# A change to a kernel

A Trainium2 kernel in raw Bass. Each change is traced through the code before it is run; then its result is given, and at the end why.

## The inputs

From the reference program:

~~~python
D_MODEL = 1024
BATCH = 1
SEQ = 256
DEPTH = 2
DEC_BATCH = 8
DEC_SEQ = 4
PAST_LEN = 1024
PAGE_SIZE = 128
HEAD_DIM = 64
MIX_W = D_MODEL
CONV_CH = MIX_W // 4
CONV_WIDTH = 31
ATTN_GROUPS = ((128, 1), (512, 4), (2048, 16))
HEADS_PER_GROUP = (MIX_W - CONV_CH) // 2 // HEAD_DIM // len(ATTN_GROUPS)
ATTN_HEADS = HEADS_PER_GROUP * len(ATTN_GROUPS)
ATTN_W = ATTN_HEADS * HEAD_DIM
ATTN_SCALE = HEAD_DIM ** -0.5
RWKV_HEADS = (MIX_W - CONV_CH - ATTN_W) // HEAD_DIM
RWKV_W = RWKV_HEADS * HEAD_DIM
LORA_DECAY = 64
LORA_AAA = 64
LORA_GATE = 128
LNX_EPS = 64e-5
ROPE_THETA = 10000.0
MEM_TOKENS = 256
XATTN_HEADS = 4
XATTN_HEAD_DIM = D_MODEL // XATTN_HEADS
D_FF = 2816
NORM_EPS = 1e-6
A_COLS = 2 * CONV_CH
B_COLS = 3 * ATTN_W
C_COLS = 3 * RWKV_W + LORA_DECAY + LORA_AAA + LORA_GATE
IN_COLS = A_COLS + B_COLS + C_COLS
F32 = jnp.float32
kernel_name = 'hymba_conv_dilated_rwkv7_macaron_step'
~~~

The reference program's inputs, by name, type and shape:

~~~text
x_prompt: float32 [1, 256, 1024]
x_sample: float32 [8, 4, 1024]
cache_conv: float32 [2, 8, 30, 256]
cache_win1_k: float32 [2, 8, 128, 2, 64]
cache_win1_v: float32 [2, 8, 128, 2, 64]
cache_win2_k: float32 [2, 8, 512, 2, 64]
cache_win2_v: float32 [2, 8, 512, 2, 64]
cache_win3_k: float32 [2, 8, 1024, 2, 64]
cache_win3_v: float32 [2, 8, 1024, 2, 64]
state_shift: float32 [2, 8, 1408]
state_wkv: float32 [2, 8, 6, 64, 64]
cache_mem_k: float32 [2, 8, 256, 4, 256]
cache_mem_v: float32 [2, 8, 256, 4, 256]
mem_prompt: float32 [1, 256, 1024]
ffn1_norm: float32 [2, 1024]
ffn1_w_gate: float32 [2, 1024, 2816]
ffn1_w_up: float32 [2, 1024, 2816]
ffn1_w_down: float32 [2, 2816, 1024]
mix_norm: float32 [2, 1024]
w_in: float32 [2, 1024, 3072]
w_out: float32 [2, 1024, 1024]
conv_w: float32 [2, 31, 256]
conv_b: float32 [2, 256]
conv_ln_g: float32 [2, 256]
conv_ln_b: float32 [2, 256]
rwkv_shift_mix: float32 [2, 1408]
rwkv_w0: float32 [2, 384]
rwkv_w_up: float32 [2, 64, 384]
rwkv_a0: float32 [2, 384]
rwkv_a_up: float32 [2, 64, 384]
rwkv_g_up: float32 [2, 128, 384]
rwkv_k_k: float32 [2, 384]
rwkv_k_a: float32 [2, 384]
rwkv_r_k: float32 [2, 6, 64]
rwkv_lnx_g: float32 [2, 384]
rwkv_lnx_b: float32 [2, 384]
xattn_norm: float32 [2, 1024]
mem_norm: float32 [2, 1024]
xattn_w_q: float32 [2, 1024, 1024]
xattn_w_kv: float32 [2, 1024, 2048]
xattn_w_o: float32 [2, 1024, 1024]
ffn2_norm: float32 [2, 1024]
ffn2_w_gate: float32 [2, 1024, 2816]
ffn2_w_up: float32 [2, 1024, 2816]
ffn2_w_down: float32 [2, 2816, 1024]
final_norm: float32 [1024]
~~~

## The kernel

This version passes the check below. Parts that the changes do not touch are left out, as marked.

~~~python
from contextlib import ExitStack
import numpy as np
import concourse.bass as bass
from concourse import mybir
F32 = mybir.dt.float32
F32R = mybir.dt.float32r
ALU = mybir.AluOpType
ACT = mybir.ActivationFunctionType
AX_X = mybir.AxisListType.X
P = 128
DEPTH, D_MODEL, D_FF = 2, 1024, 2816
TP, DEC_BATCH, DEC_SEQ = 256, 8, 4
TS = DEC_BATCH * DEC_SEQ
T = TP + TS
PAST_LEN = 1024
MEM = 256
KT = D_MODEL // P
# ... lines 18 to 22 left out
G = len(GROUPS)
CACHED = tuple(min(w, PAST_LEN) for w, _ in GROUPS)
# ... lines 25 to 32 left out
K_SEQ = tuple(reversed(range(KT)))
# ... lines 34 to 37 left out
IN_BANKS = tuple((n + 4) % 7 for n in range(7))
# ... lines 39 to 41 left out
NC_TILES = 11
IN_TILES = 24
IN_SEQ = (10, 11, 12, 13, 14, 15, *range(10), *range(16, IN_TILES))
SLAB = 2048
# ... lines 46 to 48 left out
COPY_BEHIND = tuple(("ffn1", _n) for _n in (4, 9, 14)) + tuple(("ffn2", _n) for _n in (3, 8, 13))
EARLY = KT // 2
PRESUM = {"ffn1": KT - 1, "mix": EARLY, "xattn": KT - 1, "ffn2": KT - 1}
# ... lines 52 to 55 left out
STAGES = (("ffn1", 33), ("in", 12), ("wink", 4), ("winv", 4), ("out", 4), ("q", 4), ("kv", 8),
          ("memk", 8), ("memv", 8), ("o", 4), ("ffn2", 33))
UNIT = SLAB // 2
NW = 3
VALUE_ORDER = (4, 5, 0, 1, 2, 3, 6, 7)
CACHES = ("wink", "winv", "memk", "memv")
def read_whole(name, i):
    return name in CACHES or (name == "kv" and i < K_SLABS)
ORDER = [(_name, _i) for _name, _n in STAGES for _i in range(_n)]
# ... lines 65 to 68 left out
for _i, _next in ((3, ("wink", 0)), (2, ("wink", 2)), (1, ("winv", 0)), (0, ("out", 2))):
    ORDER.remove(("kv", _i))
    ORDER.insert(ORDER.index(_next), ("kv", _i))
for _i in range(V_EARLY):
    ORDER.remove(("kv", K_SLABS + _i))
    ORDER.insert(ORDER.index(("q", 0)), ("kv", K_SLABS + _i))
# ... lines 75 to 82 stand in the diff
ORDER += PARKED
SLAB_AT = {key: n for n, key in enumerate(ORDER)}
UNITS, NUNIT, UNIT_OF_SLAB = {}, 0, {}
for _n, (_name, _i) in enumerate(ORDER):
    if not read_whole(_name, _i):
# ... lines 88 to 90 left out
def value_unit(i):
    return UNIT_OF_SLAB[SLAB_AT["kv", K_SLABS + i // 2]] + i % 2
# ... lines 93 to 102 left out
for _name, _n in (("ffn1", 8), ("mix", 8), ("xattn", 8), ("mem", 8), ("ffn2", 8), ("final", 8), ("conv_w", 2 * TAPS),
# ... lines 104 to 109 left out
for _name, _n in (("ident", P), ("ones", P), ("heads", P), ("turn", P), ("cos", T), ("sin", T), ("mask", 2 * G * TP),
                  ("mask_s", G * (P + TS)), ("ident64", HD), ("level1", 2 * HD), ("levels", len(LEVELS) * HD), ("strict", P), ("upper", P),
# ... lines 112 to 114 left out
def constants():
# ... lines 116 to 120 left out
    put("ident", np.eye(P))
# ... lines 122 to 155 left out
    put("ident64", blocks(np.eye(P)))
# ... lines 157 to 176 left out
    def done(self, ins, name=None):
        if ins is not self.last:
            n = 1 + self.left_out
            self.n += n
            ins.then_inc(self.sem, n)
            self.last, self.left_out = ins, 0
        if name is not None and self.recording:
            assert self.at.setdefault(name, self.n) == self.n, name
        return ins
# ... lines 186 to 197 left out
    def value(self, l, name):
        return l * self.total + (self.total + (self.known.get(name, 1) if self.known else 1))
# ... lines 200 to 203 left out
def program(nc, x_in, mem_in, stream, small, consts, conv_hist, wkv_in, copies, outs, known=None):
    (y_out, conv_out, kv_out, shift_out, wkv_p_out, wkv_s_out, memk_out, memv_out) = outs
    known = known or {}
    with ExitStack() as ctx:
# ... lines 208 to 211 left out
        banks8 = ctx.enter_context(nc.psum_tensor("bank", [P, 8, 512], F32))
        bank = [banks8[:, i, :] for i in range(8)]
        slots = sb("slots", [P, NSLOT, SLAB])
# ... lines 215 to 234 left out
        arena = sb("arena", [P, ARENA])
        arena_at = nc.sbuf_base - ARENA * 4
        def c(name, n, rows=P, at=0):
            return con[0:rows, CON[name] + at:CON[name] + at + n]
        ident, ones, heads = c("ident", P), c("ones", P), c("heads", P)
# ... lines 240 to 270 left out
        qx = take(KT, T)
        xq_lo = over("xq_lo", top[0], KT, T)
        pxT = take(4, 2, TP)
        top[0] += KT * T - KT * MEM
        vx = take(2, 4 * MEM)
        oxs = take(256)
        xstat = take(4, 9)
        top[0] = EXTRA_AT - KT * MEM - 24
# ... lines 279 to 285 stand in the diff
        qz_own = qz.rearrange("p k (b c) -> p k b c", b=DEC_BATCH)[:, :, :, 0:DEC_SEQ]
        hm_lo = over("hm_lo", top[0], KT, MEM)
        assert top[0] + KT * MEM <= ARENA
        mem_in_at, mem_sq_at = 17200, 19304
        memx = arena[:, mem_in_at:mem_in_at + KT * MEM].rearrange("p (k t) -> p k t", k=KT)
        mem_sq = arena[:, mem_sq_at:mem_sq_at + KT * MEM].rearrange("p (k t) -> p k t", k=KT)
        pz = qx.rearrange("p k t -> p (k t)")[:, 0:2 * DEC_BATCH * 132].rearrange("p (k c) -> p k c", k=2)
# ... lines 293 to 295 left out
        xs = take(NC_TILES, T)
        qkv = take(3 * G, T)
# ... lines 298 to 317 left out
        k2 = xs[:, C_K:C_K + J, :]
# ... lines 319 to 326 left out
        blocks1 = [xs[:, 0:8, :].rearrange("p c t -> p (c t)")[:, i * HC:(i + 1) * HC] for i in range(6)]
        lab, tm, xm, lo, ym, corner = zip(blocks0, blocks1)
        toks = [tok, h_free[:, J + 1:, :].rearrange("p c t -> p (c t)").rearrange("p (k c) -> p k c", k=3)]
        wkv_s = take(J, DEC_BATCH, HD)
# ... lines 331 to 344 left out
        top[0] = base2
        vtok = tok[:, 0:2, :].rearrange("p c (g d) -> p c g d", g=G)
        vtok_s = tok[:, 2, :].rearrange("p (g d) -> p g d", g=G)
        sp_ = take(2, G * TP)
# ... lines 349 to 354 stand in the diff
        top[0] = astat_at
        astat = take(4, 6)
        def per_chunk(start):
            flat = arena[:, start:start + 2 * 4 * CHUNKS].rearrange("p (e c) -> p e c", e=2)
# ... lines 359 to 370 left out
        tensor_done, vector_done, scalar_done = sem("tensor_done"), sem("vector_done"), sem("scalar_done")
# ... lines 372 to 385 left out
        parked_landed = [sem(f"parked_landed{i}") for i in range(len(PARKED))]
        stored = sem("stored")
        copied = sem("copied")
        TL, VL, SL, PL = (Line(s, known.get(n)) for s, n in ((tensor_done, "t"), (vector_done, "v"), (scalar_done, "s"),
                                                             (pool_done, "p")))
        store_known = known.get("stores", {})
        stores = {}
        def store_value(l, name):
            return l * (16 * NSTORE) + 16 * store_known.get(name, 1)
        block = ctx.enter_context(nc.Block())
        @block.sync
        def _(sp):
            first, gains = CON["turn"], PAR["conv_w"]
            sp.dma_start(slots[:, 0, 0:UNIT], stream[0, 0, :, 0:UNIT]).then_inc(unit_landed, 16)
            sp.dma_start(par_all[:, 0, 0:gains], small[:, 0, 0:gains]).then_inc(par_landed, 16)
            sp.dma_start(x[:, 0:EARLY], x_in[:, 0:EARLY]).then_inc(x_landed[0], 16)
            sp.wait_ge(unit_landed, 16)
            sp.dma_start(x[:, EARLY:], x_in[:, EARLY:]).then_inc(x_landed[1], 16)
            sp.dma_start(slots[:, 0, UNIT:], stream[0, 0, :, UNIT:]).then_inc(slab_landed[0], 16)
            sp.wait_ge(x_landed[0], 16)
            sp.dma_start(con[:, 0:first], consts[:, 0:first]).then_inc(start_landed, 16)
            flat = stream.rearrange("l n p c -> (l n) p c")
            for l in range(DEPTH):
                for n in range(0 if l else 1, NSLAB):
                    held = n - NSLOT if n >= NSLOT else n + NSLOT * (ROUNDS - (n >= REST))
                    line, name = (VL, ("lo", UNIT_OF_SLAB[held] + 1)) if held in UNIT_OF_SLAB else (TL, ("slab", held))
                    sp.wait_ge(line.sem, line.value(l, name) if n >= NSLOT else line.value_before(l, name))
                    sp.dma_start(slots[:, n % NSLOT, :], stream[l, n]).then_inc(slab_landed[n % NSLOT], 16)
                    if l == 0 and n == NSLOT + 4:
                        sp.dma_start(con[:, first:], consts[:, first:]).then_inc(con_landed, 16)
# ... lines 416 to 425 stand in the diff
                        sp.dma_start(dst[l], src[l]).then_inc(copied, 16)
            per = KT // Y_PARTS
            for part in range(Y_PARTS):
                k = slice(part * per, (part + 1) * per)
                sp.wait_ge(vector_done, VL.value(DEPTH - 1, ("final", "h", k.stop - 1)))
                sp.dma_start(y_out[:, k], h[:, k]).then_inc(y_stored, 16)
            sp.wait_ge(copied, 16 * 6 * DEPTH)
            sp.wait_ge(y_stored, 16 * Y_PARTS)
        @block.gpsimd
        def _(pool):
            n_stores = [0]
            def store(dst, src, name):
                pool.dma_start(dst, src).then_inc(stored, 16)
# ... lines 439 to 449 left out
            for l in range(DEPTH):
# ... lines 451 to 497 left out
                PL.done(nc.gpsimd.memset(qbd, 0.0), "q_clear")
# ... lines 499 to 502 left out
                store(kv_out[l], qkv[:, G:3 * G, :], "kv")
                pool.wait_ge(vector_done, VL.value(l, ("state", 1)))
                store(wkv_p_out[l], st, "wkv_p")
                pool.wait_ge(vector_done, VL.value(l, "wkv_s"))
                store(wkv_s_out[l], wkv_s, "wkv_s")
                pool.wait_ge(stored, store_value(l, "wkv_s"))
                pool.wait_ge(vector_done, VL.value(l, "rwkv_out"))
# ... lines 510 to 512 left out
                presum(l, "xattn", PRESUM["xattn"], sqx)
                pool.wait_ge(scalar_done, SL.value(l, ("kx", K_SEQ[-1])))
                store(memk_out[l], kx, "memk")
                pool.wait_ge(scalar_done, SL.value(l, ("vx", 7)))
                pool.wait_ge(tensor_done, TL.value(l, "oxs"))
                store(memv_out[l], vx, "memv")
# ... lines 519 to 521 left out
            pool.wait_ge(stored, 16 * NSTORE * DEPTH)
# ... lines 523 to 556 left out
        def _(pe):
# ... lines 558 to 563 left out
            for l in range(DEPTH):
# ... lines 565 to 569 left out
                def arrived(n):
                    if n >= NSLAB:
                        pe.wait_ge(parked_landed[n - NSLAB], 16 * l + 16)
                        return parked[n - NSLAB]
                    pe.wait_ge(*landed(l, n))
                    return slots[:, n % NSLOT, :]
                def split(u, k):
                    pe.wait_ge(vector_done, VL.value(l, ("lo", u)) if u >= EARLY_UNITS else VL.value(l - 1, ("next", "lo", u)))
                    return tuple(w.rearrange("p (k c) -> p k c", k=k) for w in w_halves(l, u))
# ... lines 579 to 582 left out
                def sum_squares(tag, n=T, squares=sq):
# ... lines 584 to 592 left out
                    TL.done(i, (tag, "ss"))
                def memory_sum():
# ... lines 595 to 599 left out
                    TL.done(mm(bank[7][:, 0:MEM], ones, mem_sq[:, 0, :], start=True, stop=True), ("mem", "ss"))
# ... lines 601 to 638 left out
                def columns(tag, first, tiles, src, src_name, banks, reader, waits_at=0, part=range(KT)):
                    for t in tiles:
                        b = banks[t % len(banks)]
                        if part[0] == 0:
                            claim(b, reader(t))
# ... lines 644 to 649 left out
                        if part[-1] == KT - 1:
                            TL.done(i, ("unit", first + t))
                            TL.done(i, (tag, "cols", t))
# ... lines 653 to 661 left out
                def project_raw(n):
# ... lines 663 to 670 left out
                    TL.done(i, ("in", "cols", n))
# ... lines 672 to 681 left out
                for kind, rows, off, src in ((0, slice(0, 64), 0, tmp[0:64, 0, :]), (1, slice(64, P), 0, xs[64:P, C_LO, :]),
                                             (2, slice(0, P), J * P, xs[:, C_G, :])):
# ... lines 684 to 706 left out
                def vt(j, ct):
                    return xs[:, C_V + j, ct * P:(ct + 1) * P] if ct < 2 else xs[:, C_V + j, TP:T]
# ... lines 709 to 713 left out
                def pair(ct, kind, banks):
                    for hh in range(2):
                        claim(banks[hh], (VL, ("pair", ct, kind, hh)))
                    for j in range(J):
                        for hh in range(2):
                            i = mm(bank[banks[hh]][:, j * P:(j + 1) * P], hh_rows(tile(pair_of[kind][0], j, ct), hh),
                                   hh_rows(tile(pair_of[kind][1], j, ct), hh), start=True, stop=True)
                            if j == J - 1:
                                TL.done(i, ("pair", ct, kind, hh))
                def token_rows(ct, kind, b):
                    claim(b, (SL, ("tok", ct, kind)))
                    for j in range(J):
                        s_ = vt(j, ct) if kind == 2 else tile((b_p, k_p)[kind], j, ct)
                        i = nc.tensor.transpose(bank[b][:, j * P:(j + 1) * P], s_, ident)
# ... lines 728 to 789 left out
                def right_sides(ct):
                    claim(6, (SL, ("r", ct)))
                    pe.wait_ge(scalar_done, SL.value(l, ("tok", ct, 2)))
                    pe.wait_ge(vector_done, VL.value(l, ("pair", ct, 2, 1)))
                    if ct:
                        pe.wait_ge(vector_done, VL.value(l, ("state", 0)))
                    for j in range(J):
                        o = bank[6][:, j * P:(j + 1) * P]
                        if ct:
                            mm(o, tile(a_p, j, ct), st[:, j * P:(j + 1) * P], start=True, stop=False, skip_group_check=True)
                        for hh in range(2):
                            i = mm(o[:, hh * HD:(hh + 1) * HD], lak[:, hh, j * P:(j + 1) * P],
                                   toks[ct][:, 2, j * P + hh * HD:j * P + (hh + 1) * HD], start=ct == 0, stop=True,
                                   skip_group_check=True)
# ... lines 804 to 813 left out
                def outputs_and_state(ct):
# ... lines 815 to 818 left out
                    pe.wait_ge(vector_done, VL.value(l, ("pair", ct, 4, 1)))
                    for j in range(J):
                        o = bank[4][:, j * P:(j + 1) * P]
                        if ct:
                            mm(o, st[:, j * P:(j + 1) * P], tile(r_p, j, ct), start=True, stop=False, skip_group_check=True)
                        for n in range(2):
                            for hh in range(2):
                                s_ = slice(j * P + hh * HD, j * P + (hh + 1) * HD)
                                oo = bank[4][hh * HD:(hh + 1) * HD, j * P:(j + 1) * P]
                                mm(oo, toks[ct][:, 2, s_] if n else um[:, s_], (lrk if n else lrb)[:, hh, j * P:(j + 1) * P],
                                   start=ct == 0 and n == 0, stop=n == 1, skip_group_check=True)
# ... lines 830 to 833 left out
                def turn(i6):
# ... lines 835 to 840 left out
                    i = mm(bank[b][:, 0:T], c("turn", P), qkv[:, i6, :], start=True, stop=True)
                    TL.done(i, ("turn", i6))
                piece = [0]
                def keys_on(n):
                    for _ in range(n):
# ... lines 846 to 848 left out
                        if k == 0:
                            claim(b, (SL, ("kx", t)))
                        if at == 0:
                            pe.wait_ge(scalar_done, SL.value(l, ("mem", "h", k)))
                        w = arrived(SLAB_AT["kv", t // 2]).rearrange("p (o k c) -> p o k c", o=2, k=KT)
                        i = mm(bank[b][:, 0:MEM], w[:, t % 2, k, :], hm[:, k, :], start=k == 0, stop=k == KT - 1)
                        piece[0] += 1
                    if k == KT - 1:
                        TL.done(i, ("k", "cols", t))
                        if t % 2 == 0:
                            TL.done(i, ("slab", SLAB_AT["kv", t // 2]))
# ... lines 860 to 876 left out
                pair(0, 2, (2, 3))
                for m in range(1, len(LEVELS)):
# ... lines 879 to 881 left out
                    if m < 3:
                        pair(0, 2 + m, (2, 3))
# ... lines 884 to 897 left out
                pair(1, 2, (2, 3))
                outputs_and_state(0)
                token_rows(1, 0, 7)
                pair(1, 3, (2, 3))
                pair(1, 4, (0, 1))
# ... lines 903 to 924 left out
                for j in range(J):
                    for n, src in enumerate((b_p, k_p)):
                        i = mm(bank[2][n * TS:(n + 1) * TS, j * P:(j + 1) * P], tile(src, j, 2), ident, start=True, stop=True)
                TL.done(i, ("tok", 2, 0))
                claim(3, (SL, ("tok", 2, 2)))
                for j in range(J):
                    i = mm(bank[3][TS:2 * TS, j * P:(j + 1) * P], vt(j, 2), ident, start=True, stop=True)
# ... lines 932 to 935 left out
                for j in range(J):
                    for b_ in range(DEC_BATCH):
                        col = TP + b_ * DEC_SEQ
                        for hh in range(2):
                            o = 2 * (j * TS + b_ * DEC_SEQ)
                            i = mm(bank[5][hh * HD:(hh + 1) * HD, o:o + 2 * DEC_SEQ].rearrange("p (q t) -> p q t", q=2),
                                   hh_rows(wkv_s[:, j, b_], hh), hh_rows(ar[:, :, j, col:col + DEC_SEQ], hh),
                                   start=j == 0 and b_ == 0, stop=False, skip_group_check=True)
# ... lines 944 to 948 left out
                def value_rows(ct):
                    n, rows = (P, slice(ct * P, (ct + 1) * P)) if ct < 2 else (TS, slice(TP, T))
                    claim(4, (SL, ("vtok", ct)))
                    for g in range(G):
                        i = nc.tensor.transpose(bank[4][0:n, g * P:(g + 1) * P], qkv[:, 2 * G + g, rows], ident)
# ... lines 954 to 986 left out
                for j in range(J):
                    o = bank[6][0:TS, j * P:(j + 1) * P]
                    mm(o, tmp_s[:, j * TS:(j + 1) * TS], ident, start=True, stop=False, skip_group_check=True)
                    for hh in range(2):
                        i = mm(o[:, hh * HD:(hh + 1) * HD], sm[TS:2 * TS, hh, 2, j * TS:(j + 1) * TS],
                               uv2[TS:2 * TS, j * P + hh * HD:j * P + (hh + 1) * HD], start=False, stop=True,
                               skip_group_check=True)
# ... lines 994 to 1007 left out
                for j in range(J):
                    for hh in range(2):
                        s_ = slice(j * P + hh * HD, j * P + (hh + 1) * HD)
                        oo = state_reads(1)[hh * HD:(hh + 1) * HD, j * DEC_BATCH:(j + 1) * DEC_BATCH]
                        i = mm(oo, uv2[0:2 * TS, s_], bt(sm[0:2 * TS, hh, 3, j * TS:(j + 1) * TS]), start=False, stop=True,
                               skip_group_check=True)
# ... lines 1014 to 1062 left out
                def scores(u):
# ... lines 1064 to 1066 left out
                    for g in range(G):
# ... lines 1068 to 1071 left out
                        i = mm(bank[b][:, o:o + n], qkv[r_, g, qt * P:(qt + 1) * P], qkv[r_, G + g, 0:n], start=True, stop=True)
                        if (qt == 1 and g == 1) or g == 2:
                            TL.done(i, ("scores", u, int(g == 2)))
                def turn_probs(u):
                    hh, qt = divmod(u, 2)
                    for kt in range(qt + 1):
                        claim(4 + kt, (SL, ("pT", u, kt)))
                        pe.wait_ge(vector_done, VL.value(l, ("probs", u)))
                        for g in range(G):
                            i = nc.tensor.transpose(bank[4 + kt][:, g * P:(g + 1) * P],
                                                    sp_[:, u % 2, g * (qt + 1) * P + kt * P:g * (qt + 1) * P + (kt + 1) * P], ident)
                        TL.done(i, ("pT", u, kt))
                def apply_probs(u):
                    hh, qt = divmod(u, 2)
                    b = 6
                    claim(b, (SL, ("attn", u)))
                    for g in range(G):
                        for kt in range(qt + 1):
                            pe.wait_ge(scalar_done, SL.value(l, ("pT", u, kt)))
                            i = mm(bank[b][hh * HD:(hh + 1) * HD, g * P:(g + 1) * P], vtok[:, kt, g, hh * HD:(hh + 1) * HD],
# ... lines 1092 to 1097 stand in the diff
                        pe.wait_ge(vector_done, VL.value(l, "q_rows"))
# ... lines 1099 to 1115 stand in the diff
                scores(1)
                conv_spread()
                ln_spread()
                next_states(2)
# ... lines 1120 to 1129 left out
                scores(3)
                apply_probs(1)
                keys_on(2)
                cache_scores(3)
# ... lines 1134 to 1139 stand in the diff
                keys_on(5)
                claim(3, (SL, "psT"))
                claim(4, (SL, "psn"))
                pe.wait_ge(vector_done, VL.value(l, "s_probs"))
                for g in range(G):
                    o = g * (P + TS)
                    i = nc.tensor.transpose(bank[3][:, g * 64:(g + 1) * 64], ss[0:64, o:o + P], ident[0:64, 0:64])
                TL.done(i, "psT")
                for g in range(G):
                    o = g * (P + TS)
                    i = nc.tensor.transpose(bank[4][0:TS, g * 64:(g + 1) * 64], ss[0:64, o + P:o + P + TS], ident[0:64, 0:64])
                TL.done(i, "psn")
                claim(5, (SL, "s_out"))
                pe.wait_ge(scalar_done, SL.value(l, "psn"))
                for g in range(G):
                    mm(bank[5][0:64, g * P:(g + 1) * P], psn[0:TS, g, :], vtok_s[0:TS, g, :], start=g == 0, stop=False,
                       skip_group_check=True)
                pe.wait_ge(scalar_done, SL.value(l, "psT"))
                for pair_ in range(4):
# ... lines 1159 to 1167 stand in the diff
                other_tiles = (0, 1, *range(2 + G, KT))
                def out_part(t, tiles):
                    hi, lo_ = split(UNITS["out"] + t, KT)
                    for k in tiles:
# ... lines 1172 to 1175 left out
                for t in range(NW):
                    claim(t, (VL, ("x_out", t)))
                for t in range(2):
                    out_part(t, other_tiles)
# ... lines 1180 to 1186 stand in the diff
                pe.wait_ge(vector_done, VL.value(l, "attn_lo"))
                for t in range(NW):
                    i = out_part(t, attn_tiles)
                    TL.done(i, ("unit", UNITS["out"] + t))
                    TL.done(i, ("out", "cols", t))
# ... lines 1192 to 1211 left out
                sum_squares("xattn", squares=sqx)
                for n in range(V_EARLY):
                    values(n)
                columns("q", UNITS["q"], range(KT), (xq_hi, xq_lo), lambda k: (VL, ("xattn", "x_lo", k)), range(7),
                        lambda t: (VL, ("qx", t)))
                def sample_scores(b_):
# ... lines 1218 to 1220 left out
                    for half in range(2):
                        for hd in range(4):
                            dt = 2 * hd + half
                            i = mm(bank[4][hd * 32:(hd + 1) * 32, 0:MEM], qz[:, dt, b_ * 32:(b_ + 1) * 32], w[:, dt, :],
                                   start=b_ == 0 and half == 0, stop=b_ == DEC_BATCH - 1 and half == 1, skip_group_check=True)
                    TL.done(i, ("slab", SLAB_AT["memk", b_]))
                    if b_ == DEC_BATCH - 1:
                        TL.done(i, ("xs", 8))
                pe.wait_ge(scalar_done, SL.value(l, ("kx", K_SEQ[-1])))
                for u in range(8):
# ... lines 1231 to 1233 left out
                    pe.wait_ge(vector_done, VL.value(l, ("qx", 2 * hd + 1)))
                    for dt in range(2):
                        i = mm(bank[hd][:, qt * MEM:(qt + 1) * MEM], qx[:, 2 * hd + dt, qt * P:(qt + 1) * P], kx[:, 2 * hd + dt, :],
                               start=dt == 0, stop=dt == 1)
                    TL.done(i, ("xs", u))
# ... lines 1239 to 1245 left out
                def probs_T(u):
# ... lines 1247 to 1249 left out
                    for kt in range(2):
                        i = nc.tensor.transpose(bank[b][:, kt * P:(kt + 1) * P], px[:, u, kt * P:(kt + 1) * P], ident)
                    TL.done(i, ("xpT", u))
                def prompt_half(hd, half):
# ... lines 1254 to 1259 left out
                    for kt in range(2):
                        i = mm(bank[hd][:, half * TP:(half + 1) * TP], vx[:, kt, dt * P:(dt + 1) * P], pxT[:, hd, kt, :],
# ... lines 1262 to 1267 left out
                def sample_values(batches):
                    for b_ in batches:
# ... lines 1270 to 1272 left out
                        w = arrived(SLAB_AT["memv", b_]).rearrange("p (k c) -> p k c", k=2)
                        for kt in range(2):
                            for hd in range(4):
                                i = mm(bank[5][hd * 32:(hd + 1) * 32, 0:256], pz[:, kt, b_ * P + hd * 32:b_ * P + (hd + 1) * 32],
                                       w[:, kt, hd * 256:(hd + 1) * 256], start=b_ == VALUE_ORDER[0] and kt == 0,
                                       stop=b_ == VALUE_ORDER[-1] and kt == 1, skip_group_check=True)
                        TL.done(i, ("slab", SLAB_AT["memv", b_]))
# ... lines 1280 to 1297 left out
                for d in range(2):
                    i = nc.tensor.transpose(bank[4][:, d * P:(d + 1) * P], oxs[:, d * P:(d + 1) * P], ident)
# ... lines 1300 to 1310 left out
            TL.done(i, ("final", "ss"))
        @block.scalar
        def _(act):
# ... lines 1314 to 1317 left out
            def copy(out, in_, name=None):
                return SL.done(nc.scalar.copy(out, in_), name)
# ... lines 1320 to 1344 left out
            for l in range(DEPTH):
# ... lines 1346 to 1357 left out
                def root(tag, rs_, n):
                    SL.done(fn(warm, con[:, CON["ones"]:CON["ones"] + 1], ACT.Sqrt))
                    act.wait_ge(tensor_done, TL.value(l, (tag, "ss")))
# ... lines 1361 to 1433 left out
                SL.done(fn(xs[:, t, 0:TP], f_p[:, t, 1:], ACT.Copy, scale=keep_own[:, t:t + 1]))
                SL.done(fn(bt(xs[:, t, TP:T]), f_s[:, t, :, 1:], ACT.Copy, scale=keep_own[:, t:t + 1]), ("in", t))
                for n in (NW + 4, NW + 5):
                    split(UNITS["in"] + n)
                def project(n):
                    t, b = IN_SEQ[n], IN_BANKS[n % 7] if n < FIRST_LATE else LATE_BANKS[n % 2]
                    act.wait_ge(tensor_done, TL.value(l, ("in", "cols", n)))
                    if t < NC_TILES:
                        copy(f_p[:, t, 1:], bank[b][:, 0:TP])
                        copy(f_s[:, t, :, 1:], bt(bank[b][:, TP:T]))
                        SL.done(fn(xs[:, t, :], bank[b][:, 0:T], ACT.Copy, scale=keep_own[:, t:t + 1]), ("in", t))
                    else:
                        copy(qkv[:, t - 15, :], bank[b][:, 0:T], ("in", t))
# ... lines 1447 to 1449 left out
                act.wait_ge(vector_done, VL.value(l, ("xs", C_G)))
                SL.done(fn(tmp[:, 1, :], xs[:, C_G, :], ACT.Tanh, scale=0.5), "g_tanh")
                SL.done(fn(tmp[0:64, 0, :], xs[0:64, C_LO, :], ACT.Tanh), "lo_tanh")
# ... lines 1453 to 1466 left out
                act.wait_ge(vector_done, VL.value(l, ("xs", C_K + J - 1)))
                if l == 0:
                    act.wait_ge(mem_stored, 16)
                for j in range(J):
                    SL.done(fn(w_c[:, j, :], xs[:, C_K + j, :], ACT.Square, scale=par_all[:, l, PAR["k_k"] + j:PAR["k_k"] + j + 1]),
# ... lines 1472 to 1496 left out
                act.dma_start(wkv_s, wkv_in[l]).then_inc(wkv_landed, 16)
# ... lines 1498 to 1568 left out
                def keys_out(t):
                    act.wait_ge(tensor_done, TL.value(l, ("k", "cols", t)))
                    copy(kx[:, t, :], bank[7 if t != K_SEQ[-1] else 1][:, 0:MEM], ("kx", t))
# ... lines 1572 to 1630 left out
                def turned(u):
                    for kt in range(u % 2 + 1):
                        act.wait_ge(tensor_done, TL.value(l, ("pT", u, kt)))
                        copy(spT[:, u % 2, :, kt, :], bank[4 + kt][:, 0:G * P].rearrange("p (g c) -> p g c", g=G), ("pT", u, kt))
# ... lines 1635 to 1650 left out
                act.wait_ge(vector_done, VL.value(l, "rwkv_out"))
                copy(h_hi[:, 0:2, :], h[:, 0:2, :])
                copy(h_hi[:, 5:5 + J, :], h[:, 5:5 + J, :], "mix_hi")
                attended(0)
                probs(2)
                turned(1)
                attended(1)
# ... lines 1658 to 1663 stand in the diff
                SL.done(fn(ss[0:64], ss[0:64], ACT.Exp, scale=ATTN_SCALE, bias=astat[0:64, 1, 4:5],
                           accum_out=astat[0:64, 2, 4:5]), ("exp", 4))
                attended(3)
                act.wait_ge(tensor_done, TL.value(l, "psn"))
# ... lines 1668 to 1674 left out
                        o = 160 + 4 * hh + 34 * t2
                        copy(p_own[:, :, :, o:o + 2], ps[:, 2, :, :, hh, 2 * t2:2 * t2 + 2], "psT" if (hh, t2) == (1, 1) else None)
                act.wait_ge(scalar_done, SL.value(l, ("attn", 3)))
                copy(h_hi[:, 2:2 + G, 0:TP], h[:, 2:2 + G, 0:TP], "attn_hi_p")
# ... lines 1679 to 1685 stand in the diff
                    r_ = slice(hh * HD, (hh + 1) * HD)
                    o6 = bank[6][r_, 0:G * 64].rearrange("p (g e d h t) -> p g e d h t", g=G, e=2, d=4, h=2)
                    for g in range(G):
                        copy(h[r_, 2 + g, TP:T].rearrange("p (d e t) -> p e d t", e=2, t=DEC_SEQ), o6[:, g, :, :, hh],
# ... lines 1690 to 1697 left out
                act.wait_ge(stored, store_value(l, "wkv_s"))
                for k in range(KT):
                    out_done(k)
                    gained_hi(l, "xattn", k, "xattn", xq_hi)
                    square("xattn", x, T, k, sqx)
# ... lines 1703 to 1705 left out
                root("xattn", rs, T)
# ... lines 1707 to 1730 left out
                def probs_T(u):
                    act.wait_ge(tensor_done, TL.value(l, ("xpT", u)))
                    copy(pxT[:, u // 2, :, (u % 2) * P:(u % 2 + 1) * P], bank[6 + u % 2][:, 0:2 * P].rearrange("p (k c) -> p k c", k=2),
# ... lines 1734 to 1768 left out
                act.wait_ge(stored, store_value(l, "memv"))
# ... lines 1770 to 1778 left out
        def _(dve):
# ... lines 1780 to 1805 left out
            for l in range(DEPTH):
# ... lines 1807 to 1918 left out
                def shifted(t):
                    dve.wait_ge(scalar_done, SL.value(l, ("in", t)))
                    D(stt(xs[:, t, 0:TP], f_p[:, t, 0:TP], pr("shift", t), xs[:, t, 0:TP], ALU.mult, ALU.add))
                    own = bt(xs[:, t, TP:T])
                    D(stt(own, f_s[:, t, :, 0:DEC_SEQ], pr("shift", t), own, ALU.mult, ALU.add), ("xs", t))
                def gate_in(ch):
                    n = 2 + 2 * ch
                    dve.wait_ge(tensor_done, TL.value(l, ("in", "cols", n)))
# ... lines 1927 to 1945 left out
                dve.wait_ge(tensor_done, TL.value(l, ("in", "cols", RAW - 1)))
                D(tt(qkv[:, 0, :], bank[IN_BANKS[RAW - 1]][:, 0:T], rs[:], ALU.mult), ("raw", RAW - 1))
# ... lines 1948 to 1980 left out
                def keys():
                    for j in range(J):
                        dve.wait_ge(tensor_done, TL.value(l, ("kk_spread", j)))
                        D(stt(kk[:, j, :], xs[:, C_K + j, :], pr("k_k", j), bank[SPREAD_BANKS[j]][:, 0:T], ALU.mult, ALU.mult),
# ... lines 1985 to 1988 left out
                def bonus():
                    settle()
                    for j in range(J):
                        D(stt(oT[:, j, :], xs[:, C_R + j, :], pr("r_k", j), k2[:, j, :], ALU.mult, ALU.mult), ("rkr", j))
# ... lines 1993 to 2000 left out
                def receptances():
                    D(tt(r_p, xs[:, C_R:C_R + J, :], w_c, ALU.mult), "k_and_r")
# ... lines 2003 to 2005 left out
                def gate():
                    dve.wait_ge(scalar_done, SL.value(l, "g_tanh"))
                    D(ts(xs[:, C_G, :], tmp[:, 1, :], 0.5, 0.5, ALU.mult, ALU.add), "lo_gate")
# ... lines 2009 to 2012 left out
                def pair(ct, kind, banks):
                    for hh in range(2):
                        src = j3(bank[banks[hh]][:, 0:J * P])
                        dve.wait_ge(tensor_done, TL.value(l, ("pair", ct, kind, hh)))
                        D(tt(j3((lak, lrb, lrk)[kind - 2][:, hh]), src, b3(c("strict" if kind == 2 else "upper", P)), ALU.mult),
                          ("pair", ct, kind, hh))
# ... lines 2019 to 2026 left out
                def first_level(ct):
# ... lines 2028 to 2035 left out
                    D(tt(h6(xm[ct]), h6(xm[ct]), b3(c("ident64", HD), 2 * J), ALU.add), ("x0", ct))
                    D(tt(h6(tm[ct]), h6(tm[ct]), b3(c("ident64", HD), 2 * J), ALU.add), ("t0", ct))
# ... lines 2038 to 2063 left out
                def rope(i6):
                    dve.wait_ge(tensor_done, TL.value(l, ("turn", i6)))
                    D(tt(turned, bank[2 + i6 % 2][:, 0:T], c("sin", T), ALU.mult), ("rope", i6))
                    D(tt(qkv[:, i6, :], qkv[:, i6, :], c("cos", T), ALU.mult))
                    settle()
                    D(tt(qkv[:, i6, :], qkv[:, i6, :], turned, ALU.add), "roped" if i6 == 2 * G - 1 else None)
# ... lines 2070 to 2122 left out
                pair(0, 2, (2, 3))
                for m in range(1, len(LEVELS)):
# ... lines 2125 to 2129 left out
                    if m < 3:
                        pair(0, 2 + m, (2, 3))
# ... lines 2132 to 2137 left out
                pair(1, 2, (2, 3))
                taps(POOL_TAPS, POOL_TAPS + 2)
                state(0)
                pair(1, 3, (2, 3))
                pair(1, 4, (0, 1))
# ... lines 2143 to 2146 left out
                def own(g, hh):
                    return qkv[hh * HD:(hh + 1) * HD, g, TP:T].rearrange("p (d e t) -> p e d t", e=2, t=DEC_SEQ)
                def query_rows():
                    dve.wait_ge(pool_done, PL.value(l, "q_clear"))
                    q6 = qbd.rearrange("p g (e d h t) -> p g e d h t", e=2, d=4, h=2)
# ... lines 2152 to 2162 left out
                i32 = ident[0:TS, 0:TS]
# ... lines 2164 to 2187 left out
                def next_states(j):
                    dve.wait_ge(tensor_done, TL.value(l, ("s_state", j)))
                    w = wkv_s[:, j]
                    D(tt(w, w, bank[(0, 1, 0)[j]][:, :].rearrange("p (b v) -> p b v", b=DEC_BATCH), ALU.add), ("s_state", j))
                    settle()
                    D(tt(w, w, wend[:, j, 2:].unsqueeze(2).to_broadcast([P, DEC_BATCH, HD]), ALU.mult), "wkv_s" if j == J - 1 else None)
# ... lines 2194 to 2201 left out
                D(tt(bon, bon, xs[:, C_V:C_V + J, :], ALU.mult))
                next_states(0)
                def mixed():
# ... lines 2205 to 2208 left out
                    for ch in range(2):
                        D(stt(h[:, ch, :], ycv[:, ch, :], pr("conv_beta", ch), yc2[:, ch, :], ALU.add, ALU.mult),
                          "rwkv_out" if ch else None)
# ... lines 2212 to 2225 left out
                def masked(u):
                    qt = u % 2
                    b = (2 * u) % 4
                    if u >= 2:
                        dve.wait_ge(tensor_done, TL.value(l, ("pT", u - 2, (u - 2) % 2)))
# ... lines 2231 to 2257 left out
                for pair_ in range(2):
                    masked(2 * pair_)
                    if pair_ == 0:
                        next_states(1)
                    if pair_:
# ... lines 2263 to 2265 left out
                    masked(2 * pair_ + 1)
                    if pair_ == 0:
                        ln_scaled(1)
                    softmax_out(2 * pair_, unit(2 * pair_), ("probs", 2 * pair_))
                    if pair_ == 0:
                        norms()
                        next_states(2)
                    softmax_out(2 * pair_ + 1, unit(2 * pair_ + 1), ("probs", 2 * pair_ + 1))
                    if pair_ == 0:
                        mixed()
                dve.wait_ge(tensor_done, TL.value(l, "s_scores"))
                D(tt(ss[0:64], bank[1][0:64, 0:G * (P + TS)], c("mask_s", G * (P + TS), rows=64), ALU.add), "s_scores")
                softmax_in(4, ss[0:64], 64)
                softmax_out(4, ss[0:64], "s_probs", 64)
# ... lines 2280 to 2285 left out
                for t in range(KT):
                    dve.wait_ge(tensor_done, TL.value(l, ("out", "cols", t)))
# ... lines 2288 to 2290 left out
                    gained_lo(l, "xattn", t, "xattn", l, xq_hi, xq_lo, "x_lo")
# ... lines 2292 to 2294 left out
                dve.wait_ge(scalar_done, SL.value(l, ("xattn", "rms")))
# ... lines 2296 to 2298 left out
                for t in range(KT):
                    dve.wait_ge(tensor_done, TL.value(l, ("q", "cols", t)))
                    if t == 0:
                        settle()
                    D(tt(qx[:, t, :], bank[t % 7][:, 0:T], rs[:], ALU.mult))
                    if t == 0:
                        dve.wait_ge(pool_done, PL.value(l, "qz_clear"))
                    D(tt(qz_own[:, t], bt(bank[t % 7][:, TP:T]), bt(rs[:, TP:T]), ALU.mult), ("qx", t))
# ... lines 2307 to 2312 left out
                def row_max(hd):
                    src, u = two_units(hd)
                    dve.wait_ge(tensor_done, TL.value(l, ("xs", u.stop - 1)))
# ... lines 2316 to 2329 left out
                dve.wait_ge(tensor_done, TL.value(l, ("xs", 7)))
# ... lines 2331 to 2351 left out
                for t in range(KT):
                    dve.wait_ge(tensor_done, TL.value(l, ("o", "cols", t)))
# ... lines 2354 to 2364 left out
def pack_columns(w, width=P):
    n, m = w.shape[1] // 256, 256 // width
    return w.reshape(KT, P, n, m, width).transpose(2, 1, 3, 0, 4).reshape(n, P, SLAB)
def pack_down(w):
    return w.reshape(FT, P, 2, 512).transpose(2, 0, 1, 3).reshape(FT // 2, 4, P, 512).transpose(0, 2, 1, 3).reshape(-1, P, SLAB)
# ... lines 2370 to 2379 left out
def pad(a):
    return np.concatenate([a, np.zeros(a.shape[:-1] + (SLAB - a.shape[-1],), a.dtype)], -1)
def pack_layer(i, l):
    k, v = ([i[f"cache_win{g}_{n}"][l] for g in (1, 2, 3)] for n in "kv")
    B = DEC_BATCH
# ... lines 2385 to 2391 left out
    memv = i["cache_mem_v"][l].reshape(B, 2, P, D_MODEL).transpose(0, 2, 1, 3).reshape(B, P, SLAB)
# ... lines 2393 to 2397 left out
def pack_small(i, l):
    c0 = in_order()[:NC_TILES * P] - 1664
    def cols(v):
# ... lines 2401 to 2444 left out
def unpack(r):
    B, L = DEC_BATCH, DEPTH
    y = r["out_y"].transpose(2, 1, 0).reshape(T, D_MODEL)
    conv = r["out_conv"].transpose(0, 3, 2, 1).reshape(L, HIST + B * HIST, 256)
    kv = r["out_kv"].reshape(L, 2, HD, 2, G, T).transpose(3, 4, 0, 5, 1, 2)
# ... lines 2450 to 2467 left out
    memv = r["out_memv"].transpose(0, 2, 1, 3).reshape(L, 1, MEM, 4, 256)
# ... lines 2469 to 2472 left out
    return tuple(np.ascontiguousarray(a) for a in out)
# ... lines 2474 to 2482 left out
~~~

## The check

Each version is built for the chip and then run in the instruction-level simulator with its race detector on. The run must end, and the outputs must be finite and agree with the reference within bounds. A version can fail by a data race, a semaphore race, a deadlock, NaN or inf, wrong values, a read of memory that it has not written, or a refusal by the build. The simulator fills memory that was never written with NaN and refuses most reads of bytes that still belong to an earlier tile.

## Change 1, to the kernel above

~~~diff
--- before.py
+++ after.py
@@ -75,8 +75,8 @@
 for _i in range(MEMK_EARLY):
     ORDER.remove(("memk", _i))
     ORDER.insert(ORDER.index(("kv", 5)) if _i < 2 else ORDER.index(("kv", 3 + _i)) + 1, ("memk", _i))
-PARKED = tuple(("memv", _i) for _i in range(4))
-PARKED_BEHIND = {("kv", 5): (0, 1, 2), ("kv", 7): (3,)}
+PARKED = tuple(("memv", _i) for _i in range(4)) + (("kv", 0),)
+PARKED_BEHIND = {("winv", 3): (4,), ("kv", 5): (0, 1, 2), ("kv", 7): (3,)}
 for _key in PARKED:
     ORDER.remove(_key)
 NSLAB = len(ORDER)
@@ -279,7 +279,8 @@
         kx = take(KT, MEM)
         kx_start, astat_at = top[0] - KT * MEM, top[0]
         h_flat, sq_flat = h_mem.rearrange("p a k t -> p (a k t)"), sqx.rearrange("p k t -> p (k t)")
-        parked = (sq_flat[:, 0:SLAB], h_flat[:, 0:SLAB], h_flat[:, SLAB:2 * SLAB], kx.rearrange("p k t -> p (k t)"))
+        parked = (sq_flat[:, 0:SLAB], h_flat[:, 0:SLAB], h_flat[:, SLAB:2 * SLAB], kx.rearrange("p k t -> p (k t)"),
+                  pxT.rearrange("p a b c -> p (a b c)"))
         w_more = tuple(over(name, EXTRA_AT + i * UNIT, UNIT)[:] for i, name in enumerate(("w_more_hi", "w_more_lo")))
         top[0] = EXTRA_AT
         qz = take(KT, DEC_BATCH * 36)
@@ -349,6 +350,7 @@
         spT = take(2, G, 2, P)
         qbd = h_free[:, J + 1, 0:G * 64].rearrange("p (g c) -> p g c", g=G)
         ss = take(G * (P + TS))
+        s_high = ss[:, 0:G * P].rearrange("p (g k) -> p g k", g=G)
         psn = take(G, 64)
         s_out = take(G * P)
         assert top[0] <= kx_start
@@ -416,10 +418,13 @@
                         sp.dma_start(par_all[:, :, gains:], small[:, :, gains:]).then_inc(con_landed, 16)
                         sp.dma_start(par_all[:, 1:, 0:gains], small[:, 1:, 0:gains]).then_inc(con_landed, 16)
                     for i in PARKED_BEHIND.get(ORDER[n], ()):
-                        reader = (("xattn", "ss"), ("q", "cols", KT - 1), ("q", "cols", KT - 1), ("xs", 7))[i]
+                        reader = (("xattn", "ss"), ("q", "cols", KT - 1), ("q", "cols", KT - 1), ("xs", 7), ("pT", 3, 1))[i]
                         sp.wait_ge(tensor_done, TL.value(l, reader))
                         if i == 3:
                             sp.wait_ge(stored, store_value(l, "memk"))
+                        if i == 4:
+                            sp.wait_ge(vector_done, VL.value(l, "rwkv_out"))
+                            sp.wait_ge(stored, store_value(l, "wkv_s"))
                         sp.dma_start(parked[i], stream[l, NSLAB + i]).then_inc(parked_landed[i], 16)
                     if ORDER[n] in COPY_BEHIND:
                         src, dst = copies[COPY_BEHIND.index(ORDER[n])]
@@ -1092,6 +1097,8 @@
                                    spT[:, u % 2, g, kt, :], start=kt == 0, stop=kt == qt)
                     TL.done(i, ("attn", u))
                 chunk_group = (0, 1, 1, 1, 1, 2, 2)
+                def strip(pair, ch, e):
+                    return 32 * (e + 2 * ((pair * 7 + ch) % 2))
                 def cache_scores(pair):
                     if pair == 0:
                         claim(1, (VL, "s_scores"))
@@ -1099,17 +1106,24 @@
                     w = arrived(SLAB_AT["wink", pair])
                     for ch, g in enumerate(chunk_group):
                         for e in range(2):
-                            i = mm(bank[1][e * 32:(e + 1) * 32, g * (P + TS):g * (P + TS) + P],
+                            s0 = strip(pair, ch, e)
+                            i = mm(bank[1][s0:s0 + 32, g * (P + TS):g * (P + TS) + P],
                                    q_rows[:, e, pair * 224 + ch * 32:pair * 224 + (ch + 1) * 32],
-                                   w[:, e * 896 + ch * P:e * 896 + (ch + 1) * P], start=pair == 0 and ch == 0, stop=pair == 3,
+                                   w[:, e * 896 + ch * P:e * 896 + (ch + 1) * P], start=pair == 0 and ch < 2, stop=pair == 3,
                                    skip_group_check=True)
                     TL.done(i, ("slab", SLAB_AT["wink", pair]))
                     if pair == 3:
+                        TL.done(i, "s_upper")
                         for g in range(G):
                             o = g * (P + TS) + P
-                            i = mm(bank[1][0:64, o:o + TS], qbd[:, g, :], qkv[:, G + g, TP:T], start=False, stop=True,
-                                   skip_group_check=True)
-                        TL.done(i, "s_scores")
+                            mm(bank[1][0:64, o:o + TS], qbd[:, g, :], qkv[:, G + g, TP:T], start=False, stop=True,
+                               skip_group_check=True)
+                def scores_folded():
+                    pe.wait_ge(scalar_done, SL.value(l, "s_upper"))
+                    for g in range(G):
+                        i = mm(bank[1][0:64, g * (P + TS):g * (P + TS) + P], c("ident64", 64)[64:P], s_high[64:P, g, :],
+                               start=False, stop=True, skip_group_check=True)
+                    TL.done(i, "s_scores")
                 pe.wait_ge(vector_done, VL.value(l, "roped"))
                 scores(0)
                 next_states(1)
@@ -1134,6 +1148,7 @@
                 keys_on(4)
                 turn_probs(2)
                 apply_probs(2)
+                scores_folded()
                 keys_on(3)
                 turn_probs(3)
                 apply_probs(3)
@@ -1159,9 +1174,11 @@
                     w = arrived(SLAB_AT["winv", pair_])
                     for ch, g in enumerate(chunk_group):
                         for e in range(2):
-                            i = mm(bank[5][e * 32:(e + 1) * 32, g * P:(g + 1) * P],
+                            s0 = strip(pair_, ch, e)
+                            i = mm(bank[5][s0:s0 + 32, g * P:(g + 1) * P],
                                    p_rows[:, e, pair_ * 224 + ch * 32:pair_ * 224 + (ch + 1) * 32],
-                                   w[:, e * 896 + ch * P:e * 896 + (ch + 1) * P], start=False, stop=pair_ == 3, skip_group_check=True)
+                                   w[:, e * 896 + ch * P:e * 896 + (ch + 1) * P], start=pair_ == 0 and ch == 1,
+                                   stop=pair_ == 3, skip_group_check=True)
                     TL.done(i, ("slab", SLAB_AT["winv", pair_]))
                 TL.done(i, "s_out")
                 attn_tiles = range(2, 2 + G)
@@ -1180,7 +1197,8 @@
                 claim(6, (SL, "s_attn"))
                 pe.wait_ge(scalar_done, SL.value(l, "s_out"))
                 for g in range(G):
-                    i = nc.tensor.transpose(bank[6][:, g * 64:(g + 1) * 64], s_out[0:64, g * P:(g + 1) * P], ident[0:64, 0:64])
+                    i = mm(bank[6][:, g * 64:(g + 1) * 64], s_out[:, g * P:(g + 1) * P], c("ident64", 64), start=g == 0, stop=g == G - 1,
+                           skip_group_check=True)
                 TL.done(i, "s_attn")
                 out_part(2, other_tiles)
                 keys_on(KT)
@@ -1658,6 +1676,8 @@
                 probs(3)
                 keys_out(3)
                 turned(2)
+                act.wait_ge(tensor_done, TL.value(l, "s_upper"))
+                copy(s_high[64:P], bank[1][64:P, 0:G * (P + TS)].rearrange("p (g k) -> p g k", g=G)[:, :, 0:P], "s_upper")
                 attended(2)
                 turned(3)
                 act.wait_ge(vector_done, VL.value(l, ("nmax", 4)))
@@ -1679,7 +1699,7 @@
                 keys_out(2)
                 split(UNITS["out"] + NW - 1)
                 act.wait_ge(tensor_done, TL.value(l, "s_out"))
-                copy(s_out[0:64], bank[5][0:64, 0:G * P], "s_out")
+                copy(s_out, bank[5][:, 0:G * P], "s_out")
                 split(UNITS["out"] + NW)
                 act.wait_ge(tensor_done, TL.value(l, "s_attn"))
                 for hh in range(2):
~~~

### Trace

1. Hunks in order.
 - `PARKED` gains `("kv", 0)`; `PARKED_BEHIND` gains `("winv", 3): (4,)`.
 - `parked` gains `pxT` as a fifth buffer.
 - `s_high` is a view of `ss[:, 0:G*P]`.
 - The sync queue gains a reader `("pT", 3, 1)` and two waits for i == 4.
 - `cache_scores` spreads bank 1 over four 32-row strips. `s_upper` and `scores_folded` are new.
 - `scores_folded()` is called after `apply_probs(2)`.
 - The `winv` products spread bank 5 over four strips.
 - Three transposes into bank 6 become matmuls with `ident64`.
 - ScalarE copies bank 1 rows 64:128 to `s_high`, and all rows of bank 5 to `s_out`.

2. Strips of bank 1. `strip = 32*(e + 2*((pair*7+ch)%2))`. Pair 0, ch 0 gives rows 0 and 32; ch 1 gives 64 and 96; ch 2 returns to 0 and 32. Pair 1, ch 0 has 7%2 = 1, so rows 64 and 96; pair 3, ch 6 has 27%2 = 1, also the upper rows. `start` is set for pair 0, ch 0 and ch 1, so once in each of the four quadrants. The Trainium skill's PSUM page says that such a matmul clears the bits of its whole bank on the quadrants written, and that later matmuls overwrite where a bit is clear. Group 0 in the upper rows is first written by pair 1, ch 0, with clear bits, so it overwrites. Groups 1 and 2 reach both halves in pair 0 (ch 1 to 4, ch 5 and 6). Every column that `s_high` reads is written.

3. The fold. `TL.done(i, "s_upper")` follows `TL.done(i, ("slab", ...))` on the same instruction, and `done` adds nothing when `ins is self.last`, so the name takes the same count. The `qbd` matmuls then write rows 0:64 while ScalarE may read rows 64:128; these are different quadrants. `scores_folded` waits for ScalarE's `s_upper`, then contracts rows 64:128 of `ident64` with the same rows of `s_high` into bank 1 rows 0:64. `put("ident64", blocks(np.eye(P)))` supplies an identity for each half. DVE takes bank 1 only after `s_scores`, now set here. Could it deadlock? ScalarE reaches the copy after `turned(2)`; PE has by then issued `turn_probs(2)` and cache score 3. `apply_probs(2)` needs `("pT", 2, ...)` and, for bank 6, ScalarE's `("attn", 1)`, which both precede the copy. No cycle.

4. Bank 5. The `psn` matmuls start rows 0:64 at g == 0. Pair 0, ch 1 starts rows 64 and 96. Ch 0 adds to the lower rows with start False, which is right. Upper group 0 comes from pair 1, ch 0. `s_out` now holds 128 rows; `mm(s_out[:, g*P:(g+1)*P], ident64)` has K = 128, M = 128, N = 64, and sums both halves while transposing. `start=g == 0` clears bank 6 once and the other groups overwrite. This closes.

5. Sync queue. After `winv` 3 it waits for `("pT", 3, 1)`, `rwkv_out` and the `wkv_s` store. Do these need a later slab? The key slab moved before `winv` 0 is kv 1, and the printed score and probability steps read only `wink`. No printed line before `("pT", 3, 1)` needs an `out` slab. `arrived` uses `parked_landed[4]` through n - NSLAB, with 16*l+16 per layer; `parked_landed` has one entry per parked slab. The size is 4*2*256 = 2048 = SLAB.

6. Who else owns `pxT`'s bytes? The lines are `qx = take(KT, T)`, `xq_lo = over("xq_lo", top[0], KT, T)`, `pxT = take(4, 2, TP)`. `xq_lo` starts at the same offset as `pxT` and runs 8*288 = 2304 floats, covering all 2048. Parked slab kv 0 therefore lies under `xq_lo`. DVE writes tile t at floats 288*t to 288*t+287 by `gained_lo(l, "xattn", t, ..., xq_hi, xq_lo, "x_lo")`, after `("out", "cols", t)`. Is the slab finished by then?

7. Slab kv 0 holds key tiles 0 and 1 (`t // 2`), viewed as `p (o k c)`: tile 0 is floats 0:1024, tile 1 is 1024:2048. `K_SEQ` runs 7 to 0, so tile 0 is last. ScalarE's `keys_out` reads it from bank 1 (`bank[7 if t != K_SEQ[-1] else 1]`). `keys_on(KT)` issues eight pieces before `attn_lo`. Could they be tile 0? Just before, `claim(t, (VL, ("x_out", t)))` for t in range(3) took bank 1 for output tile 1, whose accumulation is still open. A start by tile 0 there would break it, or its claim would wait for an `x_out` that cannot come. The piece counts agree with tile 1: `keys_on(3)` plus `keys_on(5)` fit tile 2, which ScalarE collects with `keys_out(2)` after tile 3, and then eight pieces make tile 1. Tile 1 ends before `("out", "cols", 0)` and is safe.

8. Tile 0 must therefore come in the left-out lines 1192 to 1211, after bank 1 is freed by `x_out` 1. The exact line is not printed, but bank ownership fixes the order. The printed DVE loop, one iteration per t, waits for out columns t and then calls `gained_lo(t)`. Since `x_out` 1 belongs to iteration 1, `xq_lo` tile 0 is written before PE may start key tile 0. Floats 0:288 hold weights k = 0, 1 and part of 2 of that tile, so they are already overwritten. After `x_out` 1, DVE goes on to tile 1 (288:576, weights k = 2 to 4), tile 2 and so on; PE reads the same floats for key tile 0.

9. Does a wait order those writes? DVE's printed wait for iteration 1 is `("out", "cols", 1)`, which PE finishes before key tile 0. Could ScalarE hold DVE back by collecting key tile 0 before `gained_hi`? Then ScalarE would wait for PE tile 0, PE for `x_out` 1, and DVE would be stopped at `gained_lo(0)` for the high part of tile 0: a cycle, which the unchanged schedule would also have. So no such order exists. The original slab lay in `slots`, where `xq_lo` could not touch it.

10. Weighing. Strips, fold and bank 6 close. The fifth parked buffer does not: key tile 0's weights share bytes with `xq_lo`, and no printed wait orders DVE's writes of tile 1 onward against PE's reads. The race detector should meet that first; the overwritten weights would otherwise give wrong keys. What remains uncertain is the unprinted place of the last key tile. The forecast is a data race in SBUF.

Verdict before the run: it fails with a data race (chance of passing: 17 in 100).

### Result

The version read memory that it had not written, or went out of bounds.

~~~text
RuntimeError: Attempt to read data for sbuf tensor arena (id: 24) accessed memory that's potentially conflicting with
  - xq_lo_57 (line 217, 
~~~

## Trying a fix

Step 8 found this fault. The refused arena read matches PE reading parked key tile 0 through `pxT`; `xq_lo_57` is `xq_lo`, which DVE has already written over it, and 217 is a line in that entry. Holding `gained_lo` until `("k", "cols", 0)` supplies the missing order.

~~~diff
--- before.py
+++ after.py
@@ -2309,5 +2309,8 @@
                     if t:
                         split(next_unit(UNITS["out"] + t - 1))
-                    gained_lo(l, "xattn", t, "xattn", l, xq_hi, xq_lo, "x_lo")
+                    if t == KT - 1:
+                        dve.wait_ge(tensor_done, TL.value(l, ("k", "cols", K_SEQ[-1])))
+                        for k in range(KT):
+                            gained_lo(l, "xattn", k, "xattn", l, xq_hi, xq_lo, "x_lo")
                     dve.wait_ge(scalar_done, SL.value(l, ("mem", "h_hi", t)))
                     low(hm_lo[:, t, :], hm[:, t, :], hm_hi[:, t, :], ("mem", "h_lo", t))
~~~

DVE now frees every output bank before it waits for key tile 0, and writes no part of `xq_lo` until PE has read both parked tiles. The query products still wait for each `x_lo`. The risk is a left-out line that needs an early `x_lo` before key tile 0, which would deadlock, or another tenant of the `pxT` bytes that the first refusal hid. The printed order makes the first unlikely. Chance of passing: 66 in 100.

The patched version passed the check.

The pass confirms that holding `gained_lo` cures the fault (not run on a chip). It gives up overlap of the low parts with the output loop. Key tile 0 uses floats 0 to 1023, so tiles 4 to 7 of `xq_lo`, from float 1152 on, are held longer than it needs. "DVE now frees every output bank" rests on left-out lines, as does key tile 0's place.

## Why change 1 failed

The check refuses most reads of bytes that belong to another tile: once `gained_lo` has written `xq_lo`, PE's matmul read of the same bytes through `arena` is refused, whatever the timing. Before the change the slab lay in `slots`, and `pxT` held only attention probabilities, filled after `xq_lo` was written.

A chip would likely be harmed too (not run): in that order the first weights of key tile 0 would be replaced, giving wrong keys.

The trace in hindsight. Step 10 went wrong: "The race detector should meet that first". The cause was reached in steps 6 to 8, but the class was not. Step 8 had already shown that "`xq_lo` tile 0 is written before PE may start key tile 0", so by its own reasoning a read of overwritten bytes would follow whatever the timing. Step 10 put the writes of later tiles above it, although the lines that could order them are left out.

It also did not apply the stated check, which "refuses most reads of bytes that still belong to an earlier tile". `over("xq_lo", ...)` passes a name of its own, while `pxT` comes from `take`. The definitions of both helpers are left out, but the message fits this class.

Step 9 claimed that no order exists for tile 1 onward. Its cycle argument covers only `gained_lo(0)`, and the lines that could order later tiles are left out, so the claim does not follow. No run shows that race, and the forecast of a failure did not need it. In the patched version the wait for `("k", "cols", 0)` orders every tile's write after PE's reads.

To carry over. When a prefetched slab is parked in a buffer that shares bytes with another named tensor, compare the slab's last read of the shared bytes with that tensor's first write to them after the slab has landed. If the write is ordered before the read, forecast a refused stale read ahead of a race.
